# A change to a kernel

A Trainium2 kernel in raw Bass. Each change is traced through the code before it is run; then its result is given, and at the end why.

## The inputs

From the reference program:

~~~python
D_MODEL = 1024
BATCH = 1
SEQ = 512
DEPTH = 1
CHUNK = 64
Q_BLOCK = 128
NORM_EPS = 1e-5
POOL_WIDTH = D_MODEL // 2
POOL_WINDOWS = (2, 4, 8, 16)
POOL_GROUPS = len(POOL_WINDOWS)
POOL_GROUP_DIM = POOL_WIDTH // POOL_GROUPS
DIFF_HEADS = 4
DIFF_HEAD_DIM = 64
DIFF_V_DIM = 2 * DIFF_HEAD_DIM
DIFF_WIDTH = DIFF_HEADS * DIFF_V_DIM
QK_WIDTH = DIFF_HEADS * 2 * DIFF_HEAD_DIM
MIX_WIDTH = POOL_WIDTH + DIFF_WIDTH
IN_WIDTH = POOL_WIDTH + 2 * QK_WIDTH + DIFF_WIDTH
ROT_DIM = DIFF_HEAD_DIM // 4
ROPE_THETA = 500000.0
MEM_LEN = 256
X_HEADS = 4
X_HEAD_DIM = D_MODEL // X_HEADS
N_EXPERTS = 32
TOP_K = 4
D_EXPERT = D_MODEL
SWIGLU_ALPHA = 1.702
SWIGLU_LIMIT = 7.0
EXPERT_BLOCK = 128
HEAD_DIM = 64
RWKV_HEADS = 12
RWKV_WIDTH = RWKV_HEADS * HEAD_DIM
DECAY_LORA = 64
ICLR_LORA = 64
GATE_LORA = 128
ATTN_GROUPS = ((128, 1), (512, 4), (2048, 16))
HEADS_PER_GROUP = 4
ATTN_HEADS = HEADS_PER_GROUP * len(ATTN_GROUPS)
ATTN_WIDTH = ATTN_HEADS * HEAD_DIM
ATTN_BLOCK = 128
def setup_inputs(seed=0):
    out = dict(first_inputs(seed))
    for name, value in second_inputs(seed + 1).items():
        if name != "x":
            out[name + "_2"] = value
    return out
def setup_inputs(seed=0):
    import zlib
    import numpy as np
    out = dict(_drawn_inputs(seed))
    spreads = {}
    factors = {'lambda_k2': 5.774,
     'xattn_norm_g': 8.0,
     'mem_norm_g': 6.171,
     'b_gu': 32.221,
     'b_down': 35.615,
     'g_post_mix_2': 3.784,
     'w2_2': 8.0,
     'lnx_w_2': 4.282,
     'lnx_b_2': 8.0,
     'g_pre_ffn_2': 2.891,
     'g_post_ffn_2': 3.934,
     'ffn_norm_g': 4.378,
     'b_router': 6.622}
    for name, (base, spread) in spreads.items():
        noise = np.random.default_rng([zlib.crc32(name.encode()), seed]).standard_normal(out[name].shape)
        drawn = base * np.exp(spread * noise) if base else spread * noise
        out[name] = __import__('jax').numpy.asarray(drawn.astype(out[name].dtype))
    for name, factor in factors.items():
        out[name] = (out[name] * factor).astype(out[name].dtype)
    return out
~~~

## The kernel

This version passes the check below. Parts that the changes do not touch are left out, as marked.

~~~python
import math
from contextlib import ExitStack, nullcontext
import concourse.bass as bass
from concourse import mybir
from concourse.alu_op_type import AluOpType as ALU
F32 = mybir.dt.float32
F32R = mybir.dt.float32r
BF16 = mybir.dt.bfloat16
I32 = mybir.dt.int32
U32 = mybir.dt.uint32
ACT = mybir.ActivationFunctionType
AX = mybir.AxisListType
P = 128
D = 1024
KD = D // P
S = 512
NT = S // P
MEM = 256
MT = MEM // P
# ... lines 20 to 23 left out
HD = 64
# ... lines 25 to 30 left out
RW = 768
RT = RW // P
# ... lines 33 to 89 left out
class Machine:
    def __init__(self, nc, ctx, dram, units):
        self.nc, self.dram, self.ctx = nc, dram, ctx
        self.ring = Ring(nc, ctx, units)
        self.psum = ctx.enter_context(nc.psum_tensor("psum", [P, 8, 512], F32))
        self.ps = [self.psum[:, i, :] for i in range(8)]
        self.X = ctx.enter_context(nc.sbuf_tensor("X", [P, NT, D], F32))
        self.cols = ctx.enter_context(nc.sbuf_tensor("cols", [P, NCOLS], F32))
        self.ident = ctx.enter_context(nc.sbuf_tensor("ident", [P, P], F32))
# ... lines 99 to 106 left out
    def sem(self, name):
        return self.ctx.enter_context(self.nc.semaphore(name))
# ... lines 109 to 114 left out
        o, _ = COLS[name]
# ... lines 116 to 124 left out
        self.sem, self.base = m.named(name)
        self.m, self.name = m, name
    def at(self, n):
        return self.base + n
    def end(self, n):
        self.m.counts[self.name] = self.base + n
# ... lines 131 to 134 left out
    loaded = Signal(m, "loaded")
# ... lines 136 to 140 left out
            sp.dma_start(m.ident[:, :], m.const("ident")).then_inc(loaded.sem, 16)
# ... lines 142 to 144 left out
def norm(m, st, src, nt, eps, xn, width=D, row=None, gate=None, dst=None, parts=None, scale=None, shift=None,
         spill=None, out=None, split=None):
    nc, ps = m.nc, m.ps
    tmp = st.enter_context(nc.sbuf_tensor(m.name("norm_stats"), [P, 4, nt], F32))
    squares, mean, root, scaled, turned, loaded, rowed, stored, whole, rounded = stage_signals(
        m, "norm_squares", "norm_mean", "norm_root", "norm_scaled", "norm_turned", "row_loaded",
        "norm_rowed", "norm_stored", "norm_whole", "norm_rounded")
    if row is not None:
        rowb = st.enter_context(nc.sbuf_tensor(m.name("norm_row"), [P, D], F32))
    final = rowed if (row is not None or gate is not None) else scaled
    w = nt * P
    turns = dst is not None or parts is not None
    with nc.Block() as block:
# ... lines 158 to 161 left out
        def _(act):
            if row is not None:
                act.dma_start(rowb[:, :], row).then_inc(loaded.sem, 16)
            for t in range(nt):
                sink = xn if xn is not src else m.psum[:, 2 * t:2 * t + 2, :].rearrange("p a b -> p (a b)")
                sink = sink[:, t, :] if xn is not src else sink
                nc.scalar.activation(sink, src[:, t, :], ACT.Square,
                                     accum_out=tmp[:, 0, t:t + 1]).then_inc(squares.sem, 1)
# ... lines 170 to 288 left out
    def end(self, n):
        self.rounded.end(n), self.ready.end(n)
# ... lines 291 to 303 left out
    nc, ps = m.nc, m.ps
    done, freed, loaded, angle, sines, roped, pooled, partner, pool_out, y_rounded = stage_signals(
        m, "tile_done", "tile_freed", "tables_loaded", "angle_step", "sines", "rot_done", "pooled", "partner_used", "pool_done",
        "y_rounded")
# ... lines 308 to 432 left out
def lambda_column(m, st, neglam):
    nc = m.nc
    rows = st.enter_context(nc.sbuf_tensor("lambda_rows", [P, 2, 2, HD], F32))
    tmp = st.enter_context(nc.sbuf_tensor("lambda_tmp", [P, 8], F32))
    loaded, step, exps = stage_signals(m, "row_loaded", "lambda_step", "lambda_exp")
# ... lines 438 to 454 left out
def diff_attention(m, st, qk, v, neglam, y, mod, split):
    nc, ps = m.nc, m.ps
    N = DH * NT
    sb = lambda name, shape: st.enter_context(nc.sbuf_tensor(name, shape, F32))
    mask, sc, a, aT = sb("mask_diff", [P, S]), sb("scores", [P, 2, 2, S]), sb("weights", [P, 2, S]), sb("weights_T", [P, 2, S])
    o, sq, stat, small = sb("o", [P, N, P]), sb("o_squares", [P, N, P]), sb("stats", [P, N, 2, 4]), sb("o_stats", [P, 4, N])
    y_high, y_low = y
    loaded, scored, maxed, expd, combined, turned, turned_out, made, out_copied, vs, os_, oturn, y_rounded, squared = stage_signals(
        m, "tables_loaded", "scored", "maxed", "exponentials", "combined", "turned", "turned_copied", "av_done",
        "av_copied", "soft_step", "o_root", "o_turned", "y_rounded", "o_squared")
    with nc.Block() as block:
# ... lines 466 to 469 left out
        def _(pe):
            T = nc.tensor
            def scores(i):
                h, n = i // NT, i % NT
                if i >= 2:
                    pe.wait_ge(maxed.sem, maxed.at(2 * (i - 2) + 2))
                for c in range(2):
                    r = slice(HD * c, HD * c + HD)
                    T.matmul(ps[2 * (i % 2) + c][:, 0:(n + 1) * P], qk[r, h, n * P:(n + 1) * P],
                             qk[r, 4 + h, 0:(n + 1) * P], start=True, stop=True).then_inc(scored.sem, 1)
            def turns(j):
                pe.wait_ge(combined.sem, combined.at(j + 1))
                if j >= 2:
                    pe.wait_ge(turned_out.sem, turned_out.at(j - 1))
                for b in range(j % NT + 1):
                    last = T.transpose(ps[4 + j % 2][:, b * P:(b + 1) * P], a[:, j % 2, b * P:(b + 1) * P], m.ident[:, :])
                last.then_inc(turned.sem, 1)
            def outputs(j):
                h, n = j // NT, j % NT
                pe.wait_ge(turned_out.sem, turned_out.at(j + 1))
                if j >= 1:
                    pe.wait_ge(out_copied.sem, out_copied.at(j))
                for b in range(n + 1):
                    last = T.matmul(ps[6][:, 0:P], aT[:, j % 2, b * P:(b + 1) * P],
                                    v[:, b, h * P:(h + 1) * P], start=(b == 0), stop=(b == n))
                last.then_inc(made.sem, 1)
# ... lines 496 to 510 left out
        def _(act):
            act.dma_start(mask[:, :], m.const("mask_diff")).then_inc(loaded.sem, 16)
            mod.start(act)
            for i in range(N + 3):
                if i < N:
                    n = i % NT
                    for c in range(2):
                        act.wait_ge(maxed.sem, maxed.at(2 * i + c + 1))
                        nc.scalar.activation(sc[:, i % 2, c, 0:(n + 1) * P], sc[:, i % 2, c, 0:(n + 1) * P], ACT.Exp,
                                             bias=stat[:, i, c, 0:1], accum_out=stat[:, i, c, 1:2]).then_inc(expd.sem, 1)
# ... lines 521 to 537 left out
        def _(dve):
# ... lines 539 to 547 left out
            for i in range(N + 2):
                if i < N:
# ... lines 550 to 552 left out
                    for c in range(2):
# ... lines 554 to 556 left out
                        V.tensor_reduce(stat[:, i, c, 0:1], sc[:, i % 2, c, 0:(n + 1) * P], AX.X, ALU.max,
                                        negate=True).then_inc(maxed.sem, 1)
# ... lines 559 to 593 left out
    nc, ps = m.nc, m.ps
# ... lines 595 to 625 left out
    nc, ps = m.nc, m.ps
# ... lines 627 to 660 left out
    nc, ps = m.nc, m.ps
# ... lines 662 to 685 left out
def cross_attention(m, st, q, kT, vm, o, split):
    nc, ps = m.nc, m.ps
    N = XH * NT
    scale = XD ** -0.5
    sb = lambda name, shape: st.enter_context(nc.sbuf_tensor(name, shape, F32))
    p, pT, stat = sb("x_probs", [P, 4, MEM]), sb("x_probs_T", [P, 2, MT, S]), sb("x_stats", [P, N, 4])
    o_high, o_low = o
    scored, maxed, expd, combined, turned, turned_out, made, out_copied, vs, biased, o_rounded = stage_signals(
        m, "scored", "maxed", "exponentials", "combined", "turned", "turned_copied", "av_done", "av_copied", "soft_step",
        "exp_bias", "y_rounded")
    with nc.Block() as block:
# ... lines 697 to 729 left out
        def _(act):
            for i in range(N + 2):
                if i < N:
# ... lines 733 to 735 left out
                    nc.scalar.activation(p[:, i % 4, :], ps[i % 4][:, 0:MEM], ACT.Exp, bias=stat[:, i, 1:2], scale=scale,
                                         accum_out=stat[:, i, 2:3]).then_inc(expd.sem, 1)
# ... lines 738 to 773 left out
def route(m, st, hT, gates, slots, members, index, flag, eye):
    nc, ps = m.nc, m.ps
    sb = lambda name, shape, dt=F32: st.enter_context(nc.sbuf_tensor(name, shape, dt))
# ... lines 777 to 783 left out
    loaded, logit, step, exps, ranked, onehot, listed = stage_signals(
        m, "tables_loaded", "logits_done", "route_step", "gate_exp", "ranked", "rank_onehot", "listed")
# ... lines 786 to 816 left out
            act.dma_start(cst[:, 0, :], m.const("before")).then_inc(loaded.sem, 16)
# ... lines 818 to 880 left out
class SplitBiases:
    def __init__(self, m, st, bias):
        self.m, self.bias = m, bias
        self.full = st.enter_context(m.nc.sbuf_tensor("bias_full", [96, 3 * D], F32))
        self.loaded, self.step = stage_signals(m, "biases_loaded", "bias_step")
    def load(self, act):
        m, full, loaded = self.m, self.full, self.loaded
# ... lines 888 to 890 left out
    def split(self, pool):
        Q, full, bias, loaded, step = self.m.nc.gpsimd, self.full, self.bias, self.loaded, self.step
# ... lines 893 to 906 left out
def experts(m, st, index, bias, eye, table, hidden):
    nc, ps, ring = m.nc, m.ps, m.ring
    sb = lambda name, shape, dt=F32: st.enter_context(nc.sbuf_tensor(name, shape, dt))
# ... lines 910 to 915 left out
    flat = lambda b: b[:, :, :].rearrange("p k s -> p (k s)")
# ... lines 917 to 927 left out
    N = UE + DNN - U0
    slot = lambda n: ring.buf[:, n % NSLOT, :]
    with nc.Block() as block:
# ... lines 931 to 971 left out
        def _(pe):
# ... lines 973 to 981 left out
            def parts(high_x, low_x, n):
# ... lines 983 to 1091 left out
        def _(dve):
# ... lines 1093 to 1099 left out
            def rest_of_x(n):
                dve.wait_ge(x_rounded.sem, n)
                V.tensor_tensor(flat(x_low), wide(6), flat(x_high).bitcast(F32), ALU.subtract).then_inc(x_ready.sem, 1)
            def rest_of_h(n):
                dve.wait_ge(h_rounded.sem, n)
                V.tensor_tensor(flat(h_low), wide(6), flat(h_high).bitcast(F32), ALU.subtract).then_inc(h_split.sem, 1)
# ... lines 1106 to 1121 left out
            mark(sel_g, slice(0, 1)).then_inc(sel_g_ready.sem, 1)
            mark(sel_d, slice(0, 1)).then_inc(sel_d_ready.sem, 1)
# ... lines 1124 to 1131 left out
            mark(sel_g, slice(1, 2)).then_inc(sel_g_ready.sem, 1)
# ... lines 1133 to 1150 left out
def moe_exit(m, members, bias, eye, flag, gates, slots, table, table_over, hidden, place, x, scale, shift, rr, Z, split):
    nc, ps = m.nc, m.ps
    R0, R1 = CAP // P, S // P
    N = NT * TOPK
    at = lambda kb, name, shape, dt=F32: place.at(kb, f"exit_{name}", shape, dt)
    fetched = [at(32 + 4 * i if i < 15 else 128 + 4 * (i - 15), "fetched", [D]) for i in range(18)]
    xn, whole = [[fetched[4 * t + i if t else 16 + i] for t in range(NT)] for i in range(2)]
    rowb, stat = at(124, "norm_row", [D]), at(140, "norm_stats", [NT, 6])
# ... lines 1159 to 1167 left out
    flat = lambda b: b[:, :, :].rearrange("p k s -> p (k s)")
# ... lines 1169 to 1173 left out
    added, weighed, squares, mean, root, scaled, turned, whole_made, rounded, over_added, diagonal, summed, cleared = stage_signals(
# ... lines 1175 to 1185 left out
    with nc.Block() as block:
# ... lines 1187 to 1230 left out
        def _(pe):
# ... lines 1232 to 1279 left out
            for t in range(NT):
# ... lines 1281 to 1283 left out
                for k in range(KD):
                    last = T.transpose(ps[2 * t + k // 4][:, k % 4 * P:(k % 4 + 1) * P], xn[t][:, k * P:(k + 1) * P], m.ident[:, :])
                    if k % 4 == 3:
                        last.then_inc(turned.sem, 1)
        @block.scalar
        def _(act):
            act.dma_start(rowb[:, :], m.row("final_norm_g")).then_inc(loaded.sem, 16)
            with when(act):
                with act.Fori(0, (R1 - R0) * E) as i:
                    act.wait_ge(x_turned.sem, i + 1)
                    nc.scalar.copy(flat(xT), wide(6)).then_inc(x_ready.sem, 1)
# ... lines 1295 to 1297 left out
                    nc.scalar.copy(flat(hT), wide(6)).then_inc(hT_ready.sem, 1)
                    act.wait_ge(down_done.sem, i + 1)
                    act.wait_ge(y_stored.sem, i * 16 + y_stored.at(0))
                    nc.scalar.copy(y[:, :], wide(4)).then_inc(y_copied.sem, 1)
            def square(src, t, i):
                nc.scalar.activation((whole, xn)[i][t][:, :], src, ACT.Square, scale=1.0 / 32, accum_out=stat[:, t, i:i + 1]).then_inc(squares.sem, 1)
            def parts(t):
                for h in range(2):
                    act.wait_ge(turned.sem, turned.at(2 * t + h + 1))
# ... lines 1307 to 1318 left out
            for t in range(NT):
# ... lines 1320 to 1324 left out
                nc.scalar.activation(stat[:, t, 4:6], stat[:, t, 2:4], ACT.Sqrt).then_inc(root.sem, 1)
# ... lines 1326 to 1329 left out
        def _(dve):
# ... lines 1331 to 1335 left out
            with when(dve):
                for r in range(R1 - R0):
                    with dve.Fori(0, E) as e:
                        i = e + r * E
                        V.tensor_tensor(oc[:, :, :], iota[:, :].unsqueeze(1).to_broadcast([P, NT, P]),
                                        members[:, :, bass.ds(e, 1)].to_broadcast([P, NT, P]), ALU.is_equal).then_inc(onehot.sem, 1)
                        V.tensor_scalar(sel[:, :], eye[:, bass.ds(e, 1)].to_broadcast([96, P]), 1.0, None, ALU.mult).then_inc(prep.sem, 1)
                        dve.wait_ge(listed.sem, i + 1)
                        V.tensor_reduce(lf[:, :], ps[6][:, 0:2], AX.X, ALU.add).then_inc(prep.sem, 1)
# ... lines 1345 to 1382 left out
            def stats(t):
                dve.wait_ge(squares.sem, squares.at(2 * t + 2))
                V.tensor_scalar(stat[:, t, 2:3], stat[:, t, 0:1], EPS1, None, ALU.add).then_inc(mean.sem, 1)
                dve.wait_ge(mean.sem, mean.at(3 * t + 1))
                V.scalar_tensor_tensor(stat[:, t, 3:4], stat[:, t, 2:3], EPS2, stat[:, t, 1:2], ALU.mult, ALU.add).then_inc(mean.sem, 1)
                dve.wait_ge(root.sem, root.at(t + 1))
                V.reciprocal(rr[:, t, :], stat[:, t, 4:6]).then_inc(mean.sem, 1)
# ... lines 1390 to 1410 left out
class Modulation:
    def __init__(self, m, st, out, half):
        self.m, self.out, self.half = m, out, half
        sb = lambda name, shape: st.enter_context(m.nc.sbuf_tensor(m.name(name), shape, F32))
        self.silu_c, self.row, self.ones = sb("silu_c", [P, KD, 32]), sb("mod_row", [P, 2, UC]), sb("mod_ones", [P, 1])
        self.silu, self.made, self.copied, self.turned, self.step, self.cleared = stage_signals(
            m, "silu_done", "mod_made", "mod_copied", "mod_turned", "mod_step", "mod_cleared")
# ... lines 1418 to 1424 left out
    def products(self, pe, i):
        m, T = self.m, self.m.nc.tensor
        if 1 <= i <= self.UNITS:
            u = i - 1
            pe.wait_ge(self.copied.sem, self.copied.at(i))
            for j in range(2):
                last = T.matmul(m.ps[7][:, UC + 2 * u + j:UC + 2 * u + j + 1], self.row[:, u % 2, j * P:(j + 1) * P],
                                self.ones[:, :], start=True, stop=True)
            last.then_inc(self.turned.sem, 1)
        if i < self.UNITS:
            if i == 0:
                pe.wait_ge(self.silu.sem, self.silu.at(1))
                pe.wait_ge(self.cleared.sem, self.cleared.at(2))
            w = m.ring.take(pe, KD)
            for k in range(KD):
                q = slice(32 * (k % 4), 32 * (k % 4) + 32)
                ins = T.matmul(m.ps[7][q, 0:UC], self.silu_c[:, k, :], w[:, k, :], start=(k < 4), stop=(k >= 4))
                if k == 0:
                    m.ring.release(ins)
            ins.then_inc(self.made.sem, 1)
    def copy(self, act, i):
        if i < self.UNITS:
            act.wait_ge(self.made.sem, self.made.at(i + 1))
            self.m.nc.scalar.copy(self.row[:, i % 2, :], self.m.ps[7][:, 0:UC]).then_inc(self.copied.sem, 1)
    def finish(self, dve):
        m, V, h = self.m, self.m.nc.vector, self.half
        out = self.out[:, 3 * h:3 * h + 3, :]
        dve.wait_ge(self.turned.sem, self.turned.at(self.UNITS))
# ... lines 1453 to 1460 left out
    nc, ps = m.nc, m.ps
# ... lines 1462 to 1477 left out
def project_attention(m, st, x, split, qk, v, Z, rr):
    nc, ps = m.nc, m.ps
    sb = lambda name, shape, dt=F32: st.enter_context(nc.sbuf_tensor(name, shape, dt))
    rot, cs, sn, t1, t2 = sb("rot2", [P, P]), sb("cos2", [P, S]), sb("sin2", [P, S]), sb("rot2_a", [P, S]), sb("rot2_b", [P, S])
    done, freed, loaded, step, partner, roped = stage_signals(
        m, "tile_done", "tile_freed", "tables_loaded", "rope_step", "partner_used", "rot_done")
    n_qk, n_v = 2 * RT, 3 * NT
    with nc.Block() as block:
# ... lines 1486 to 1489 left out
        def _(pe):
            def turn(j):
# ... lines 1492 to 1496 left out
                nc.tensor.matmul(ps[4 + j % 4][:, :], rot[:, :], qk[:, j, :], start=True, stop=True).then_inc(roped.sem, 1)
# ... lines 1498 to 1515 left out
        def _(act):
# ... lines 1517 to 1519 left out
            for i in range(n_qk + n_v):
                if i < n_qk and i % 2 == 0:
                    split.round(act, i // 2 + 1)
                elif i >= n_qk and (i - n_qk) % NT == 0 and i + NT < n_qk + n_v:
                    split.round(act, RT + (i - n_qk) // NT + 1)
                act.wait_ge(done.sem, done.at(i + 1))
                if i < n_qk:
                    nc.scalar.copy(qk[:, i, :], ps[i % 4][:, :]).then_inc(freed.sem, 1)
                else:
                    u, t = (i - n_qk) // NT, (i - n_qk) % NT
                    nc.scalar.copy(v[:, t, u * UC:(u + 1) * UC], ps[i % 4][:, 0:UC]).then_inc(freed.sem, 1)
        @block.vector
        def _(dve):
            V = nc.vector
            def rope(j):
                dve.wait_ge(roped.sem, roped.at(j + 1))
                V.tensor_tensor(t1[:, :], qk[:, j, :], cs[:, :], ALU.mult).then_inc(step.sem, 1)
                V.tensor_tensor(t2[:, :], ps[4 + j % 4][:, :], sn[:, :], ALU.mult).then_inc(partner.sem, 1)
                dve.wait_ge(step.sem, step.at(2 * j + 1))
                dve.wait_ge(partner.sem, partner.at(j + 1))
                V.tensor_tensor(qk[:, j, :], t1[:, :], t2[:, :], ALU.add).then_inc(step.sem, 1)
                dve.wait_ge(step.sem, step.at(2 * j + 2))
            split.rest(dve, 1)
            for t in range(NT):
                V.tensor_scalar(m.X[:, t, :], Z[:, t, :], rr[:, t, 0:1], None, ALU.mult)
            for u in range(2, 4):
                split.rest(dve, u)
            dve.wait_ge(loaded.sem, loaded.at(48))
            for u in range(4, 9):
                split.rest(dve, u)
                rope(2 * u - 8)
                rope(2 * u - 7)
            rope(10)
            rope(11)
    split.end(9)
# ... lines 1555 to 1564 stand in the diff
    def groups(n):
        b = min(2, n + 1)
# ... lines 1567 to 1573 stand in the diff
        def _(sp):
            sp.dma_start(kept_X, m.X[:, :, :].rearrange("p a b -> p (a b)")).then_inc(X_stored.sem, 16)
            m.ring.load(sp, mod.UNITS)
            sp.wait_ge(X_stored.sem, X_stored.at(16))
# ... lines 1578 to 1642 stand in the diff
        @block.vector
        def _(dve):
            V = nc.vector
            mod.clear(dve)
            dve.wait_ge(loaded.sem, loaded.at(48))
            for i in range(N + 2):
                if i < N:
                    n = i % NT
# ... lines 1651 to 1679 stand in the diff
    sb = lambda name, shape, dt=F32: st.enter_context(nc.sbuf_tensor(name, shape, dt))
    raw, wa, sq = sb("shift_in", [P, 2, 1 + S]), sb("low_rank_in", [P, S]), sb("kk_squares", [P, S])
    bonus_out = sb("bonus_out", [P, S])
    w2a2, heads, reset = sb("w2a2", [P, RW]), sb("heads", [P, P]), sb("reset", [P, S])
    sw, cs, before, a, W, Winv, Wprev, t1 = [m.X[:, i // 2, i % 2 * S:(i % 2 + 1) * S] for i in range(8)]
    loaded, done, freed, low_rank, shifted, tanhed, rated, decayed, scanned, squared, rooted, raised, product, \
        summed, totalled, step, pair_done, stored = stage_signals(
            m, "tables_loaded", "tile_done", "tile_freed", "low_rank_done", "shifted", "tanh_done", "rates_done",
            "decays_done", "scanned", "kk_squared", "kk_rooted", "decay_raised", "bonus_product", "kk_summed", "bonus_summed", "rwkv_step",
            "pair_done", "rows_stored")
    mu = [18, 19] + [t for j in range(RT) for t in (j, RT + j, 2 * RT + j)]
    target = [wa[:, :], pg[:, :]] + [x[:, j, :] for j in range(RT) for x in (R, K, V)]
    N = len(mu)
    with nc.Block() as block:
        @block.sync
        def _(sp):
            m.ring.load(sp, N // 2)
        @block.tensor
        def _(pe):
# ... lines 1699 to 1726 left out
            bonus_sums(RT - 1)
        @block.scalar
        def _(act):
# ... lines 1730 to 1733 left out
            for i in range(N):
# ... lines 1735 to 1742 left out
                A.copy(raw[:, i % 2, 1:1 + S], ps[i % 4][:, :]).then_inc(freed.sem, 1)
# ... lines 1744 to 1748 left out
                if i >= 2 and q == 0:
# ... lines 1750 to 1752 left out
                    A.activation(sw, ps[4][:, :], ACT.Sigmoid, bias=m.col("w0", j)).then_inc(rated.sem, 1)
                    A.activation(a, ps[5][:, :], ACT.Sigmoid, bias=m.col("a0", j)).then_inc(rated.sem, 1)
                if i >= 2 and q == 1:
# ... lines 1756 to 1758 left out
                    A.activation(W, cs, ACT.Exp, scale=-DECAY).then_inc(raised.sem, 1)
                    A.activation(Winv, cs, ACT.Exp, scale=DECAY).then_inc(raised.sem, 1)
                    act.wait_ge(scanned.sem, scanned.at(2 * j + 2))
                    A.activation(Wprev, before, ACT.Exp, scale=-DECAY).then_inc(raised.sem, 1)
# ... lines 1763 to 1768 left out
            act.wait_ge(pair_done.sem, pair_done.at(RT))
            act.dma_start(bonus[:, (RT - 1) * S:RT * S], bonus_out[:, :]).then_inc(stored.sem, 16)
            act.wait_ge(stored.sem, stored.at(16 * RT))
        @block.vector
        def _(dve):
# ... lines 1774 to 1784 left out
            def decays(j):
# ... lines 1786 to 1790 left out
                Z.tensor_tensor(before, cs, sw, ALU.subtract).then_inc(scanned.sem, 1)
# ... lines 1792 to 1835 left out
def recurrence(m, st, R, K, V, KA, B, wend, pg, bonus, y, room, split):
    nc, ps = m.nc, m.ps
# ... lines 1838 to 1857 left out
    X, BK, XT = [carve(ring, "slots", H12, HD) for _ in range(3)]
# ... lines 1859 to 1870 left out
    sb = lambda name, shape: st.enter_context(nc.sbuf_tensor(name, shape, F32))
    g2, bonus_in, stat = sb("g2", [P, RW]), sb("bonus", [P, RT, S]), sb("y_stats", [P, 5, H12])
# ... lines 1873 to 1936 left out
    with nc.Block() as block:
# ... lines 1938 to 1947 left out
        def _(pe):
# ... lines 1949 to 1990 left out
                    half_columns(dve_bank("X", t, l, g), U, X, g, l, 0).then_inc(d_filled.sem, 1)
# ... lines 1992 to 2016 left out
            def outputs(t):
                pe.wait_ge(d_freed.sem, d_done("SA", t, 1, 1))
                for par, r in enumerate(side):
                    bank = act_bank("Y", t, par)
                    for j in range(RT):
                        for rows in side:
                            T.matmul(bank[rows, j * HD:(j + 1) * HD], RK[rows, t % 2, 6 * par + j, :], tok[t % 2][3][rows, j, r], start=True, stop=False)
                        for rows in side:
                            last = T.matmul(bank[rows, j * HD:(j + 1) * HD], RB[rows, t % 2, 6 * par + j, :], SA[rows, j, r], start=False, stop=True)
                    last.then_inc(a_filled.sem, 1)
                banks = [dve_bank("Y", t, par) for par in range(2)]
                for j in range(RT):
                    for par, r in enumerate(side):
                        for c, rows in enumerate(side):
                            s = slice(t * P + c * HD, t * P + c * HD + HD)
                            last = T.matmul(banks[par][rows, j * HD:(j + 1) * HD], R[r, j, s], ST[r, (2 * t + c) % 3, j, :], start=True, stop=True)
                        if j == RT - 1:
                            last.then_inc(d_filled.sem, 1)
# ... lines 2035 to 2120 left out
        def _(act):
# ... lines 2122 to 2126 left out
            def copy(dst, view, *name):
                n = a_no[name]
                act.wait_ge(a_filled.sem, a_filled.at(n + 1))
                nc.scalar.copy(dst, view(ps[n % 4])).then_inc(a_freed.sem, 1)
            def outputs(t):
                if t > 0:
                    act.wait_ge(varied.sem, varied.at(t))
                for par in range(2):
                    copy(Y[:, par, :, :], as6, "Y", t, par)
# ... lines 2136 to 2138 left out
            def roots(t):
                act.wait_ge(varied.sem, varied.at(t + 1))
                nc.scalar.activation(stat[:, 3, :], stat[:, 2, :], ACT.Sqrt).then_inc(rooted.sem, 1)
# ... lines 2142 to 2152 left out
            def high_parts(t):
                for h in range(2):
                    act.wait_ge(d_freed.sem, d_done("gate", t, h))
                    nc.scalar.copy(half(y_high, h)[:, :, t * P:(t + 1) * P], half(c_, h)).then_inc(rounded.sem, 1)
# ... lines 2157 to 2193 left out
        def _(pool):
            Q = nc.gpsimd
# ... lines 2196 to 2216 left out
        def _(dve):
# ... lines 2218 to 2236 left out
            def states(t, c):
                n = 2 * t + c
                step_(Z.tensor_tensor(tmp, as6(bank("ST", t, c)), ST[:, n % 3, :, :], ALU.add))
                Z.tensor_tensor(ST[:, (n + 1) % 3, :, :], tmp, wend[:, :, n:n + 1].to_broadcast([P, RT, HD]), ALU.mult).then_inc(d_freed.sem, 1)
# ... lines 2241 to 2243 left out
            def outputs(t):
                if t > 0:
                    dve.wait_ge(a_filled.sem, a_filled.at(a_no["yT", t - 1, 1] + 1))
                dve.wait_ge(a_freed.sem, a_done("Y", t, 1))
                for par in range(2):
                    Z.tensor_tensor(y4[:, :, par, :], as6(bank("Y", t, par)), Y[:, par, :, :], ALU.add).then_inc(d_freed.sem, 1)
                dve.wait_ge(d_freed.sem, d_done("Y", t, 1))
                step_(Z.tensor_reduce(stat[:, 0, :], y12, AX.X, ALU.add))
                step_(Z.tensor_scalar(stat[:, 1, :], stat[:, 0, :], 1.0 / HD, None, ALU.mult))
                Z.tensor_tensor(y12, y12, over(stat[:, 1, :]), ALU.subtract).then_inc(centred.sem, 1)
            def variances(t):
                dve.wait_ge(squared.sem, squared.at(t + 1))
                step_(Z.tensor_reduce(stat[:, 0, :], squares, AX.X, ALU.add))
                Z.tensor_scalar(stat[:, 2, :], stat[:, 0, :], 1.0 / HD, GN_EPS, ALU.mult, ALU.add).then_inc(varied.sem, 1)
            def scales(t):
                dve.wait_ge(rooted.sem, rooted.at(t + 1))
                step_(Z.reciprocal(stat[:, 4, :], stat[:, 3, :]))
                Z.tensor_tensor(y12, y12, over(stat[:, 4, :]), ALU.mult).then_inc(scaled.sem, 1)
# ... lines 2262 to 2290 left out
            for t in range(NT):
# ... lines 2292 to 2296 left out
                for kind, dst, mask in (("BK", BK, up), ("RB", RB[:, t % 2, :, :], upeq), ("RK", RK[:, t % 2, :, :], upeq)):
                    for par in range(2):
                        Z.tensor_tensor(heads(dst, par), as6(bank(kind, t, par)), six(mask), ALU.mult).then_inc(d_freed.sem, 1)
# ... lines 2300 to 2313 left out
                                dve.wait_ge(d_freed.sem, d_done("X", t, l - 1, g))
# ... lines 2315 to 2339 left out
def merge(m, st, y, x, split, kept_oT, M):
    nc, ps = m.nc, m.ps
    sb = lambda name, shape, dt=F32: st.enter_context(nc.sbuf_tensor(name, shape, dt))
    sig, sums = sb("gate_sigmoids", [P, 4, S]), sb("merged", [P, 2, S])
    wb, oT = m.X[:, 0:2, :], m.X[:, 2, :].rearrange("p (k s) -> p k s", k=2)
    M_high, M_low = M
    loaded, done, sigmoid, freed, step, rounded, parted = stage_signals(
        m, "tables_loaded", "tile_done", "rates_done", "tile_freed", "rwkv_step", "x_rounded", "x_parted")
    with nc.Block() as block:
# ... lines 2349 to 2373 left out
        def _(act):
            act.dma_start(wb[:, :, :].rearrange("p k n -> p (k n)"), m.dram["w_b"]).then_inc(loaded.sem, 16)
            act.dma_start(oT[:, :, :].rearrange("p k s -> p (k s)"), kept_oT).then_inc(loaded.sem, 16)
            split.round(act, 1)
            for u in range(4):
# ... lines 2379 to 2388 left out
                for j in range(2):
                    act.wait_ge(step.sem, step.at(2 * u + j + 1))
                    nc.scalar.copy(M_high[:, 2 * u + j, :], sums[:, j, :]).then_inc(rounded.sem, 1)
# ... lines 2392 to 2415 left out
def project_tokens(m, x, split, z, kept_X):
    nc, ps = m.nc, m.ps
    done, freed, loaded = stage_signals(m, "tile_done", "tile_freed", "tables_loaded")
    N = 4 * NT
    with nc.Block() as block:
# ... lines 2421 to 2434 left out
        def _(act):
            act.dma_start(m.X[:, :, :].rearrange("p t d -> p (t d)"), kept_X).then_inc(loaded.sem, 16)
            for i in range(N):
# ... lines 2438 to 2440 left out
                nc.scalar.copy(z[:, i % 4, i // 4 * UC:(i // 4 + 1) * UC], ps[i % 8][:, 0:UC]).then_inc(freed.sem, 1)
# ... lines 2442 to 2447 left out
    nc, ps = m.nc, m.ps
# ... lines 2449 to 2479 left out
def ffn_out(m, F, z, st):
    nc, ps = m.nc, m.ps
# ... lines 2482 to 2484 left out
    N = KF // 2
    with nc.Block() as block:
# ... lines 2487 to 2507 left out
        def _(act):
            for u in range(N):
                split.round(act, u)
                nc.scalar.copy(F_high[:, u % 2, :, :], F[:, 2 * u:2 * u + 2, :]).then_inc(rounded.sem, 1)
# ... lines 2512 to 2526 left out
def split_token_tile(m, w, x, ktiles, t, bank, first):
    ts = slice(t * P, (t + 1) * P)
    for k in range(ktiles):
        parts = ((x[0][:, k, ts], w[0]), (x[0][:, k, ts], w[1]), (x[1][:, k, ts], w[0]))
# ... lines 2531 to 2537 left out
class Room:
    def __init__(self, m, st, name, kbytes, base=None):
        self.m, self.base = m, m.nc.sbuf_base if base is None else base
        if st is not None:
            st.enter_context(m.nc.sbuf_tensor(name, [P, kbytes * 256], F32))
    def at(self, kbytes, name, shape, dt=F32):
        return self.m.nc.alloc_sbuf_tensor_at(self.m.name(name), [P] + list(shape), dt, offset=self.base + int(kbytes * 1024))
# ... lines 2545 to 2563 left out
def program(nc, dram, upto=99):
    with ExitStack() as ctx:
# ... lines 2566 to 2572 left out
        new = lambda st, name, shape, dt=F32: st.enter_context(nc.sbuf_tensor(name, shape, dt))
# ... lines 2574 to 2576 left out
        bias = new(moe, "bias", [96, 3 * D], BF16)
        mem_room = ctx.enter_context(ExitStack())
        mem = new(mem_room, "mem", [P, MT, D])
        with ExitStack() as st:
            y_room = Room(m, st, "y_room", 32)
            y = y_room.pair(0, "y", KD)
            qk, v = new(st, "qk", [P, 8, S]), new(st, "v", [P, NT, 512])
            with ExitStack() as st2:
# ... lines 2585 to 2587 left out
                with ExitStack() as st3:
                    norm(m, st3, m.X, NT, EPS1, xn, parts=x, scale=m.col("attn_norm_g", 0, 8), split=split)
                with ExitStack() as st3:
                    flat = mem[:, :, :].rearrange("p a b -> p (a b)")
                    angle, sin, cos, half = (flat[:, i * S:(i + 1) * S] for i in range(4))
                    rot_a, rot_b = (y_room.at(16 + 2 * i, n, [S]) for i, n in enumerate(("rot_a", "rot_b")))
# ... lines 2594 to 2597 left out
                    project_first(m, x, split, up, qk, v, y, tabs)
# ... lines 2599 to 2601 left out
            with ExitStack() as st2:
                split = Split(m, weight_parts(m, st2), ahead=Modulation.UNITS)
                with ExitStack() as st3:
                    diff_attention(m, st3, qk, v, neglam[:, 0:1], y, Modulation(m, st3, cols2, 0), split)
                add_projection(m, y, split, (mem, dram["mem"]))
        if upto < 3: return finish(m)
        with ExitStack() as st:
            kT, vm = new(st, "memory_k", [P, KD, MEM]), new(st, "memory_v", [P, MT, D])
            q = new(st, "x_q", [P, KD, S])
            with ExitStack() as st2:
                xn, memT = new(st2, "mem_n", [P, MT, D]), pair(st2, "mem_T", KD, MEM)
                split = Split(m, weight_parts(m, st2))
                norm(m, st2, mem, MT, EPS1, xn, parts=memT, scale=m.col("mem_norm_g", 0, 8), split=split)
                memory_kv(m, memT, split, kT, vm, SplitBiases(m, st2, bias))
            x = pair(st, "x_hT", KD)
            with ExitStack() as st2:
                split = Split(m, weight_parts(m, st2))
                xn = q[:, :, :].rearrange("p k s -> p (k s)").rearrange("p (t d) -> p t d", t=NT)
                norm(m, st2, m.X, NT, EPS1, xn, parts=x, scale=m.col("xattn_norm_g", 0, 8), split=split)
# ... lines 2621 to 2631 left out
        with ExitStack() as st:
# ... lines 2633 to 2643 left out
            with ExitStack() as st2:
                experts(m, st2, index, bias, eye, table, hidden)
            x = mix_place.pair(0, "mix_hT", KD)
            weights = tuple(mix_place.at(92 + 16 * i, f"w_{n}", [2, SLOT], F32R) for i, n in enumerate(("high", "low")))
            split = Split(m, weights)
            Z, rr = mix_place.at(32, "final_row", [NT, D]), mix_place.at(140.125, "final_scales", [NT, 2])
            moe_exit(m, members, bias, eye, flag[:, :], gates, slots, table, table_over, hidden, mix_place, x, cols2[:, 1, :],
                     cols2[:, 0, :], rr, Z, split)
        moe.close()
        if upto < 5: return finish(m)
        with ExitStack() as st:
            room = Room(m, st, "mix_room", 124)
            assert room.base == mix_place.base
            R, B, K, V, KA = (room.at(32 + 12 * i, f"rwkv_{n}", [RT, S]) for i, n in enumerate(("r", "b", "k", "v", "ka")))
            qk, v = room.at(56, "dil_qk", [2 * RT, S]), room.at(80, "dil_v", [NT, RW])
            with ExitStack() as st2:
                project_attention(m, st2, x, split, qk, v, Z, rr)
            split = Split(m, weights, ahead=Modulation.UNITS)
# ... lines 2662 to 2668 stand in the diff
                with ExitStack() as st3:
                    rwkv_inputs(m, st3, x, split, R, K, V, KA, B, wend, pg, kept["bonus"])
                if upto < 7: return finish(m)
                with ExitStack() as st3:
                    split = Split(m, weights, widths=[RT * UC if i % 3 == 0 and i < 12 else SLOT for i in range(16)])
                    y = room.at(44, "y_high", [RT, S], F32R), room.at(32, "y_low", [RT, S], F32R)
                    recurrence(m, st3, R, K, V, KA, B, wend, pg, kept["bonus"], y,
                               room.at(92, "recurrence_room", [32 * 256])[:, :], split)
                if upto < 8: return finish(m)
            M = room.pair(56, "merged", KD)
            with ExitStack() as st2:
                merge(m, st2, y, x, split, kept["oT"], M)
            if upto < 9: return finish(m)
            z, row = room.at(0, "mix_z", [NT, D]), room.at(16, "gate_row_mix", [D])
            project_tokens(m, M, split, z, kept["X"])
            gate_row(m, cols2[:, 2, :], row[:, :])
            norm(m, st, z, NT, EPS2, z, gate=row[:, :])
        if upto < 10: return finish(m)
        with ExitStack() as st:
            F = new(st, "ffn_inner", [P, KF, S])
            with ExitStack() as st2:
# ... lines 2690 to 2692 left out
                with ExitStack() as st3:
                    xn = new(st3, "ffn2_xn", [P, NT, D])
                    norm(m, st3, m.X, NT, EPS2, xn, parts=x + (x_room.at(16, "ffn2_hT", [KD, S]),), scale=cols2[:, 4, :], shift=cols2[:, 3, :], split=split)
# ... lines 2696 to 2709 left out
def constants():
# ... lines 2711 to 2714 left out
    c = {"ident": i == j, "before": i < j, "ones": np.ones((P, P)), "heads": i // HD == j // HD}
# ... lines 2716 to 2792 left out
~~~

## The check

Each version is built for the chip and then run in the instruction-level simulator with its race detector on. The run must end, and the outputs must be finite and agree with the reference within bounds. A version can fail by a data race, a semaphore race, a deadlock, NaN or inf, wrong values, a read of memory that it has not written, or a refusal by the build. The simulator fills memory that was never written with NaN and refuses most reads of bytes that still belong to an earlier tile.

## Change 1, to the kernel above

~~~diff
--- before.py
+++ after.py
@@ -1555,10 +1555,13 @@
     done.end(n_qk + n_v), freed.end(n_qk + n_v), loaded.end(48), step.end(2 * n_qk), partner.end(n_qk), roped.end(n_qk)
 def dilated_attention(m, st, qk, v, oT, kept, kept_X, mod, split, room):
     nc, ps = m.nc, m.ps
-    N = 4 * NT
+    N = 2 * NT
     sb = lambda name, shape, dt=F32: st.enter_context(nc.sbuf_tensor(name, shape, dt))
     masks = [sb("mask4", [P, S]), sb("mask16", [P, S]), sb("mask_band", [P, 2 * P])]
-    (sc, pT), stat = room, sb("dil_stats", [P, N, 4])
+    sc, stat = room[0], sb("dil_stats", [P, N, 3, 2])
+    flat = m.X[:, :, :].rearrange("p t d -> p (t d)")
+    W = 10 * P
+    pT = [[flat[:, 0:W], flat[:, W:2 * W]], [flat[:, 2 * W:3 * W], room[1][:, :]]]
     loaded, scored, masked, maxed, expd, combined, turned, turned_out, made, out_copied, vs, stored, X_stored = stage_signals(
         m, "tables_loaded", "scored", "masked", "maxed", "exponentials", "combined", "turned", "turned_copied", "av_done",
         "av_copied", "soft_step", "rows_stored", "X_stored")
@@ -1567,7 +1570,10 @@
         return [(1, 0, n + 1, 0), (2, 0, n + 1, n + 1), (0, n + 1 - b, b, 2 * (n + 1))]
     def blocks(n):
         return [(g, k0 + b) for g, k0, nb, _ in groups(n) for b in range(nb)]
-    parts = [(len(blocks(i % NT)) + 3) // 4 for i in range(N)]
+    def chunks(n):
+        w = len(blocks(n))
+        return [(h, q, min(4, w - q)) for h in range(2) for q in range(0, w, 4)]
+    parts = [len(chunks(i % NT)) for i in range(N)]
     before = [sum(parts[:i]) for i in range(N + 1)]
     with nc.Block() as block:
         @block.sync
@@ -1578,65 +1584,81 @@
         @block.tensor
         def _(pe):
             T = nc.tensor
-            def scores(i):
-                j, n = i // NT, i % NT
-                r = slice(HD * (j % 2), HD * (j % 2) + HD)
-                if i >= 1:
-                    pe.wait_ge(masked.sem, masked.at(3 * i))
-                for b, (g, k0, nb, _) in enumerate(groups(n)):
-                    c = (4 * g + j) // 2
-                    T.matmul(ps[b][:, 0:nb * P], qk[r, c, n * P:(n + 1) * P], qk[r, RT + c, k0 * P:(k0 + nb) * P],
-                             start=True, stop=True).then_inc(scored.sem, 1)
-            def turns(a):
-                bl = blocks(a % NT)
-                pe.wait_ge(combined.sem, combined.at(a + 1))
-                if a >= 1:
-                    pe.wait_ge(turned_out.sem, turned_out.at(before[a]))
-                for b in range(len(bl)):
-                    last = T.transpose(ps[3 + b // 4][:, b % 4 * P:(b % 4 + 1) * P], sc[:, a % 2, b * P:(b + 1) * P], m.ident[:, :])
-                    if b % 4 == 3 or b == len(bl) - 1:
-                        last.then_inc(turned.sem, 1)
+            def scores(i, b):
+                u = 3 * i + b
+                if u >= 2:
+                    pe.wait_ge(masked.sem, masked.at(u - 1))
+                n = i % NT
+                g, k0, nb, _ = groups(n)[b]
+                c = 2 * g + i // NT
+                for h in range(2):
+                    r = slice(HD * h, HD * h + HD)
+                    last = T.matmul(ps[2 * (u % 2) + h][:, 0:nb * P], qk[r, c, n * P:(n + 1) * P],
+                                    qk[r, RT + c, k0 * P:(k0 + nb) * P], start=True, stop=True)
+                last.then_inc(scored.sem, 1)
+            def turns(a, k):
+                h, q, w = chunks(a % NT)[k]
+                c = before[a] + k
+                pe.wait_ge(combined.sem, combined.at(2 * a + h + 1))
+                if c >= 2:
+                    pe.wait_ge(turned_out.sem, turned_out.at(c - 1))
+                for b in range(w):
+                    last = T.transpose(ps[4 + c % 2][:, b * P:(b + 1) * P], sc[:, a % 2, h, (q + b) * P:(q + b + 1) * P], m.ident[:, :])
+                last.then_inc(turned.sem, 1)
             def outputs(a):
-                j, n = a // NT, a % NT
-                bl = blocks(n)
+                p, bl = a // NT, blocks(a % NT)
                 pe.wait_ge(turned_out.sem, turned_out.at(before[a + 1]))
                 if a >= 1:
                     pe.wait_ge(out_copied.sem, out_copied.at(a))
                 for b, (g, kb) in enumerate(bl):
-                    h = 4 * g + j
-                    last = T.matmul(ps[6][HD * (j % 2):HD * (j % 2) + HD, 0:P], v[:, kb, h * HD:(h + 1) * HD],
-                                    pT[:, a % 2, b * P:(b + 1) * P], start=(b == 0), stop=(b == len(bl) - 1))
+                    for h in range(2):
+                        o = (4 * g + 2 * p + h) * HD
+                        last = T.matmul(ps[6][HD * h:HD * h + HD, 0:P], v[:, kb, o:o + HD], pT[a % 2][h][:, b * P:(b + 1) * P],
+                                        start=(b == 0), stop=(b == len(bl) - 1))
                 last.then_inc(made.sem, 1)
-            scores(0)
+            for b in range(3):
+                scores(0, b)
             for i in range(N + 2):
-                if i + 1 < N:
-                    scores(i + 1)
-                if i >= 2:
-                    outputs(i - 2)
-                mod.products(pe, i)
-                if 1 <= i <= N:
-                    turns(i - 1)
+                mod.products(pe, 2 * i)
+                for b in range(3):
+                    if i + 1 < N and b < 2:
+                        scores(i + 1, b)
+                    if 1 <= i <= N:
+                        for k in range(parts[i - 1] * b // 3, parts[i - 1] * (b + 1) // 3):
+                            turns(i - 1, k)
+                    if i + 1 < N and b == 2:
+                        scores(i + 1, b)
+                    if b == 0 and i >= 2:
+                        outputs(i - 2)
+                    if b == 1:
+                        mod.products(pe, 2 * i + 1)
         @block.scalar
         def _(act):
             for b, name in zip(masks, ("mask_mod4", "mask_mod16", "mask_band")):
                 act.dma_start(b[:, :], m.const(name)).then_inc(loaded.sem, 16)
             mod.start(act)
             for i in range(N + 1):
+                mod.copy(act, 2 * i)
                 if i < N:
                     w = len(blocks(i % NT)) * P
                     act.wait_ge(maxed.sem, maxed.at(i + 1))
-                    nc.scalar.activation(sc[:, i % 2, 0:w], sc[:, i % 2, 0:w], ACT.Exp, bias=stat[:, i, 0:1],
-                                         accum_out=stat[:, i, 1:2]).then_inc(expd.sem, 1)
-                mod.copy(act, i)
+                    for h in range(2):
+                        nc.scalar.activation(sc[:, i % 2, h, 0:w], sc[:, i % 2, h, 0:w], ACT.Exp, bias=stat[:, i, 0, h:h + 1],
+                                             accum_out=stat[:, i, 1, h:h + 1]).then_inc(expd.sem, 1)
                 if i >= 1:
                     a = i - 1
-                    w = len(blocks(a % NT))
+                    if a == 0:
+                        act.wait_ge(X_stored.sem, X_stored.at(16))
                     if a >= 2:
                         act.wait_ge(made.sem, made.at(a - 1))
-                    for q in range(parts[a]):
-                        n = min(4, w - 4 * q) * P
-                        act.wait_ge(turned.sem, turned.at(before[a] + q + 1))
-                        nc.scalar.copy(pT[:, a % 2, 4 * q * P:4 * q * P + n], ps[3 + q][:, 0:n]).then_inc(turned_out.sem, 1)
+                    for k, (h, q, w) in enumerate(chunks(a % NT)):
+                        c = before[a] + k
+                        if k == parts[a] // 2:
+                            mod.copy(act, 2 * i + 1)
+                        act.wait_ge(turned.sem, turned.at(c + 1))
+                        nc.scalar.copy(pT[a % 2][h][:, q * P:(q + w) * P], ps[4 + c % 2][:, 0:w * P]).then_inc(turned_out.sem, 1)
+                else:
+                    mod.copy(act, 1)
             act.wait_ge(out_copied.sem, out_copied.at(N))
             act.dma_start(kept, oT[:, :, :].rearrange("p a s -> p (a s)")).then_inc(stored.sem, 16)
             act.wait_ge(stored.sem, stored.at(16))
@@ -1651,29 +1673,31 @@
                     if i >= 2:
                         dve.wait_ge(turned.sem, turned.at(before[i - 1]))
                     for b, (g, k0, nb, at) in enumerate(groups(n)):
-                        dve.wait_ge(scored.sem, scored.at(3 * i + b + 1))
+                        u = 3 * i + b
+                        dve.wait_ge(scored.sem, scored.at(u + 1))
                         full = 2 if b == 2 else NT
-                        V.scalar_tensor_tensor(sc[:, i % 2, at * P:(at + nb) * P], ps[b][:, 0:nb * P], HD ** -0.5,
-                                               masks[b][:, (full - nb) * P:full * P], ALU.mult, ALU.add).then_inc(masked.sem, 1)
+                        mask = masks[b][:, (full - nb) * P:full * P].unsqueeze(1).to_broadcast([P, 2, nb * P])
+                        V.scalar_tensor_tensor(sc[:, i % 2, :, at * P:(at + nb) * P], m.psum[:, 2 * (u % 2):2 * (u % 2) + 2, 0:nb * P],
+                                               HD ** -0.5, mask, ALU.mult, ALU.add).then_inc(masked.sem, 1)
                     dve.wait_ge(masked.sem, masked.at(3 * i + 3))
-                    V.tensor_reduce(stat[:, i, 0:1], sc[:, i % 2, 0:len(blocks(n)) * P], AX.X, ALU.max, negate=True).then_inc(maxed.sem, 1)
+                    V.tensor_reduce(stat[:, i, 0, :], sc[:, i % 2, :, 0:len(blocks(n)) * P], AX.X, ALU.max, negate=True).then_inc(maxed.sem, 1)
                 if 1 <= i <= N:
                     a = i - 1
-                    dve.wait_ge(expd.sem, expd.at(a + 1))
-                    V.reciprocal(stat[:, a, 2:3], stat[:, a, 1:2]).then_inc(vs.sem, 1)
+                    dve.wait_ge(expd.sem, expd.at(2 * a + 2))
+                    V.reciprocal(stat[:, a, 2, :], stat[:, a, 1, :]).then_inc(vs.sem, 1)
                     dve.wait_ge(vs.sem, vs.at(a + 1))
                     w = len(blocks(a % NT)) * P
-                    V.tensor_scalar(sc[:, a % 2, 0:w], sc[:, a % 2, 0:w], stat[:, a, 2:3], None, ALU.mult).then_inc(combined.sem, 1)
+                    for h in range(2):
+                        V.tensor_scalar(sc[:, a % 2, h, 0:w], sc[:, a % 2, h, 0:w], stat[:, a, 2, h:h + 1], None, ALU.mult).then_inc(combined.sem, 1)
                 if i >= 2:
                     a = i - 2
-                    j, n = a // NT, a % NT
-                    r = slice(HD * (j % 2), HD * (j % 2) + HD)
+                    p, n = a // NT, a % NT
                     dve.wait_ge(made.sem, made.at(a + 1))
-                    V.tensor_copy(oT[r, j // 2, n * P:(n + 1) * P], ps[6][r, 0:P]).then_inc(out_copied.sem, 1)
+                    V.tensor_copy(oT[:, p, n * P:(n + 1) * P], ps[6][:, 0:P]).then_inc(out_copied.sem, 1)
                 if i == N:
                     split.head(dve)
             mod.finish(dve)
-    loaded.end(48), scored.end(3 * N), masked.end(3 * N), maxed.end(N), expd.end(N), combined.end(N)
+    loaded.end(48), scored.end(3 * N), masked.end(3 * N), maxed.end(N), expd.end(2 * N), combined.end(2 * N)
     turned.end(before[N]), turned_out.end(before[N]), made.end(N), out_copied.end(N), vs.end(N), stored.end(16), X_stored.end(16)
 def rwkv_inputs(m, st, x, split, R, K, V, KA, B, wend, pg, bonus):
     nc, ps = m.nc, m.ps
@@ -2662,7 +2686,7 @@
             with ExitStack() as st2:
                 oT = new(st2, "dil_oT", [P, 2, S])
                 dilated_attention(m, st2, qk, v, oT, kept["oT"], kept["X"], Modulation(m, st2, cols2, 1), split,
-                                  (room.at(32, "dil_scores", [2, 10 * P]), room.at(42, "dil_probs_T", [2, 10 * P])))
+                                  (room.at(32, "dil_scores", [2, 2, 10 * P]), room.at(100, "dil_probs_T", [10 * P])))
             if upto < 6: return finish(m)
             with ExitStack() as st2:
                 wend, pg = new(st2, "rwkv_wend", [P, RT, 8]), new(st2, "rwkv_gate_in", [P, S])
~~~

### Trace

1. Hunks in order.
- Setup: `N` goes from 16 to 8 (two heads per trip). `sc` is now [2,2,1280] at room 32. `stat` is [N,3,2]. `pT` becomes three 1280-float pieces of `m.X` plus `room[1]`.
- `chunks`/`parts`: transposes come in chunks of up to 4 blocks per head.
- PE: scores use banks 0-3, transposes banks 4 and 5, outputs bank 6; scores, turns and `mod.products` are interleaved anew.
- Scalar: two exps per trip, an `X_stored` wait, and `mod.copy` moved.
- Vector: paired mask, max, reciprocal and copy.
- End counts: `expd` and `combined` become 2N.
- Caller: room addresses for `sc` and `pT`.

2. Sizes. `groups` gives 3, 6, 8, 10 blocks for n=0..3. `chunks` gives 2, 4, 4, 6. So `before` = 0,2,6,10,16,18,22,26,32. Each chunk is at most 4 blocks, 512 floats, one bank. `stat` shrinks from 256 to 192 bytes per partition.

3. Memory of `sc`: 2*2*1280*4 = 20 KiB, so 32 to 52. `qk` starts at 56 and `x` ends at 32. `Z` at 32 to 48 was last read in the previous phase's block. No live overlap.

4. Memory of `pT`. In `m.X`, 3*1280 = 3840 of 4096 floats. Does the write race with the store `sp.dma_start(kept_X, m.X...)`? Scalar makes every `pT` write, and at a=0 it runs `act.wait_ge(X_stored.sem, X_stored.at(16))` first; one DMA increments it, so 16 means complete. X is needed later only after `project_tokens` reloads `kept_X`. Closed.

5. `room[1]` at 100 to 105 lies inside `weights` high (92 + 16 KiB, [2, SLOT]). With UC=256 (768/3) and KD=8, a slot is 2048 floats, 8 KiB, so 100 is the start of slot 1. Does `split.head(dve)` at i=N write it while outputs(7) still reads? The body of `head` is left out. But the consumers `merge` and `project_attention` start with `split.round(act, 1)` and `split.rest(dve, 1)`, so head covers unit 0, which is slot 0 (92 to 100, low 108 to 116). The printed lines show no overlap; the exact body is unseen.

6. Scores. u=0 and 1 start freely. u=2 waits masked 1, u=3 masked 2, last u=23 masked 22. Unit u-2, the last user of the bank pair 2*(u%2), is then consumed. The two heads sit on rows 0-63 and 64-127, different row tiles, but in different banks, so the Trainium skill's PSUM warning about row tiles in one bank is met. `scored` rises on the second matmul; the TensorE page of the Trainium skill states that matmuls complete in program order. c = 2g + i//NT equals the old (4g+j)//2 for j=2p+h. Max RT+c = 11 of 12.

7. Mask operand. `m.psum[:, 2*(u%2):+2, 0:nb*P]`, the mask and the destination are all [P,2,nb*P]. One PSUM input, SBUF output, mask repeated with step 0 as in the router code's `unsqueeze(1).to_broadcast`. The reduce gives [P,2] into `stat[:, i, 0, :]`, after `masked.at(3*i+3)`. Legal.

8. Reuse of `sc`. At i the Vector engine waits `turned.at(before[i-1])`, e.g. i=2: 2, i=5: 16, i=7: 22; that is all chunks of i-2. Exp waits maxed i+1. The scale waits `expd.at(2*a+2)`, both heads, then `vs`. Transposes wait `combined.at(2*a+h+1)`: a=0, h=1 gives 2; a=7, h=1 gives 16 = 2N. Closed.

9. Transposes. Chunk c in bank 4+c%2 waits `turned_out.at(c-1)`, so copy c-2 is done; the copy waits `turned.at(c+1)`. The last c=31 raises both to 32. `pT[a%2]` is rewritten at a>=2 after made a-1, i.e. outputs(a-2). Closed.

10. Outputs. Two groups are open in bank 6 at once, partitions 0-63 and 64-127. Does the second `start` clear the first's bits? The Trainium skill says the zero region is bank by quadrants written; 0-1 and 2-3 are disjoint, and groups in different quadrants are independent. The column tiles have full K=128, so no row-tile clash. `pT[a%2][h][:, b*P]` matches the copy's q+b. The Vector copy takes all 128 partitions to `oT[:, p, ...]`, the old r and j//2. Overwriting waits `out_copied.at(a)`.

11. Deadlock, first trips. PE: scores(0,0..2), products(0), scores(1,0) needs masked 2, scores(1,1) masked 3, products(1) needs copied 1, given by scalar `mod.copy(act, 0)` at the head of trip 0. scores(1,2) needs masked 4, Vector trip 1's first mask, for which scored 4 is posted. Scalar `mod.copy(act, 1)` needs made 2 from products(1). It moves.

12. Middle trip i=4 (a=3, parts 6). Turns k: b=0 0,1; b=1 2,3; then products(9); b=2 4,5. Scalar does copies k=0,1,2, then `mod.copy(act, 9)` at k=3. PE turn k=3 needs only copy k=1, so products(9) is reached; it needs copied 9, from `mod.copy(act, 8)` at the trip's start. With parts 4: PE issues k=0,1 before products, scalar stops at k=2. With parts 2: k=0 before, scalar stops at k=1. None crosses.

13. scores(i+1,2) needs mask u=3(i+1), so Vector trip i+1, which needs all turns(i-1) and made i-1. Both are issued earlier in PE trip i (outputs(i-2) at b=0), as scores(i+1,2) comes after the b=2 turns. scores(i+1,1) needs only masked 3i+3, from trip i. Outputs(i-2) needs turned_out before[i-1], from scalar trip i-1. No cycle.

14. Last trips: i=8 does turns(7), i=9 outputs(7); Vector i=9 copies it, out_copied 8, releasing scalar's store. UNITS works out at 12 (24 columns, two per unit); products reach index 19, copies 17, enough. Bank 7 accesses stay alternated by `made` and `copied`. End counts match 24, 24, 8, 16, 16, 32, 32, 8, 8, 8.

15. Weighing. No step leaves an unordered access, a wrong count or a wrong index. The riskiest new access is `pT` in `m.X`, closed by the `X_stored` wait; next is room 100 beside `split.head`, closed by the slot parity that the later `round`/`rest` calls show. The forecast is a pass.

Verdict before the run: it passes the check (chance of passing: 88 in 100).

### Result

The version passed the check. It also gave the right result on a Trainium2 chip.

## Why change 1 passed

A near version deadlocked:

~~~text
DeadlockException: Deadlock detected!
simulate(): machine quiescent with 46 timeline(s) still parked — deadlock:
  core 0 I-7743: parked on SemWait { wait: SyncWait { sync_type: semaphore, id: 106, ant_name: Some("weights_used"), wait_mode: sem_ge_imm, wait_value: Some(439), wait_reg: None }, receive_overhead_ns: 0 }
  core 0 I-7888: parked on SemWait { wait: SyncWait { sync_type: semaphore, id: 224, ant_name: Some("masked"), wait_mode: sem_ge_imm, wait_value: Some(10), wait_reg: None }, receive_overhead_ns: 29 }
[cut]
~~~

From that version to this one:

~~~diff
--- before.py
+++ after.py
@@ -1629,8 +1629,8 @@
                     if i + 1 < N and b == 2:
                         scores(i + 1, b)
+                    if b == 0 and i >= 2:
+                        outputs(i - 2)
                     if b == 1:
                         mod.products(pe, 2 * i + 1)
-                if i >= 2:
-                    outputs(i - 2)
         @block.scalar
         def _(act):
~~~

The change could most easily have broken at the place of `outputs(i - 2)` on the PE queue. In trip i, `scores(i + 1, 2)` waits `masked.at(u - 1)` with u = 3(i+1)+2, which is the first mask of Vector trip i+1. Vector reaches it only after trip i's tail, `dve.wait_ge(made.sem, made.at(a + 1))` with a = i-2, so after `outputs(i - 2)`. Here `if b == 0 and i >= 2:` followed by `outputs(i - 2)` puts that work ahead of the b = 2 scores.

The near version issued `outputs(i - 2)` after the whole b loop. At i = 2, PE stood at `scores(3, 2)`: u = 11, masked 10, if `masked` starts at 0. Masks of Vector trips 0 to 2 give 9; the tenth belongs to trip 3, behind a wait for `outputs(0)`, which PE had queued later. The message parks one instruction on "masked" at 10, which fits. The "weights_used" wait at 439 is likely the ring's load stalled behind the stopped PE. The rule comes from the code: a queue that waits on its own later instruction never moves.

The trace in hindsight. The forecast was right. Step 13 decided it: it derived the need for mask 3(i+1), then for made i-1, and closed it with `outputs(i-2)` at b = 0, exactly what the near version lacks. Step 5 errs in one point, which step 15 repeats: `merge` and `project_attention` work on other `Split` objects, while the one given to `dilated_attention` goes on to `rwkv_inputs`, whose lines for it are left out, so the calls it quotes show only the usual pattern. The other steps hold. Step 5 rested on left-out lines (the body of `head`), as it said; step 14's UNITS of 12 is inferred, since its line is not printed. The pass settles, for the simulator, the doubt about room 100 beside `split.head(dve)`, and the stated chip result agrees in values.

To carry over. When work is interleaved anew on one engine's in-order queue, take each wait on it, follow the other engine's loop back to what that trip needs, and check that this engine issues all of it earlier.
